# A change to a kernel

A Trainium2 kernel in raw Bass. Each change is traced through the code before it is run; then its result is given, and at the end why.

## The inputs

From the reference program:

~~~python
D_MODEL = 1024
BATCH = 1
SEQ = 1024
DEPTH = 1
DEC_BATCH = 8
DEC_SEQ = 8
PAST_LEN = 8192
PAGE_SIZE = 128
HEAD_DIM = 64
N_RET_HEADS = 8
N_ATT_HEADS = 8
RET_WIDTH = N_RET_HEADS * HEAD_DIM
ATT_WIDTH = N_ATT_HEADS * HEAD_DIM
MIX_WIDTH = RET_WIDTH + ATT_WIDTH
W_IN_COLS = 4 * RET_WIDTH + 3 * ATT_WIDTH
RET_CHUNK = 128
DIL_PATTERNS = ((128, 1), (512, 4), (2048, 16))
MAX_WINDOW = 2048
ATT_BLOCK = 128
N_BUCKETS = 32
MAX_DISTANCE = 2048
ROPE_BASE = 10000.0
D_FF = -(-8 * D_MODEL // (3 * 256)) * 256
NORM_EPS = 1e-6
GN_EPS = 1e-5
kernel_name = 'hymba_retention_dilated_swa_decoder_step'
_drawn_inputs = setup_inputs
def setup_inputs(seed: int = 0) -> dict:
    key = jax.random.key(seed)
    ks = jax.random.split(key, 20)
    f32 = jnp.float32
    L = min(MAX_WINDOW, PAST_LEN)
    nrm = lambda k, shape, s: jax.random.normal(k, shape, f32) * s
    gain = lambda k, shape: 1.0 + 0.05 * jax.random.normal(k, shape, f32)
    return {
        'x_prompt': nrm(ks[0], (BATCH, SEQ, D_MODEL), 1.0),
        'x_sample': nrm(ks[1], (DEC_BATCH, DEC_SEQ, D_MODEL), 1.0),
        'state_ret': nrm(ks[2], (DEPTH, DEC_BATCH, N_RET_HEADS, HEAD_DIM, HEAD_DIM), 1.0),
        'cache_k_win': nrm(ks[3], (DEPTH, DEC_BATCH, L, N_ATT_HEADS, HEAD_DIM), 1.0),
        'cache_v_win': nrm(ks[4], (DEPTH, DEC_BATCH, L, N_ATT_HEADS, HEAD_DIM), 1.0),
        'rel_bias': nrm(ks[5], (N_BUCKETS, N_ATT_HEADS), 0.5),
        'w_in': nrm(ks[6], (DEPTH, D_MODEL, W_IN_COLS), D_MODEL ** -0.5),
        'g_ret': gain(ks[7], (DEPTH, N_RET_HEADS, HEAD_DIM)),
        'w_out': nrm(ks[8], (DEPTH, MIX_WIDTH, D_MODEL), MIX_WIDTH ** -0.5),
        'g_pre_mix': gain(ks[9], (DEPTH, D_MODEL)),
        'g_post_mix': gain(ks[10], (DEPTH, D_MODEL)),
        'g_pre_ffn': gain(ks[11], (DEPTH, D_MODEL)),
        'g_post_ffn': gain(ks[12], (DEPTH, D_MODEL)),
        'w_gu': nrm(ks[13], (DEPTH, D_MODEL, 2 * D_FF), D_MODEL ** -0.5),
        'w_down': nrm(ks[14], (DEPTH, D_FF, D_MODEL), D_FF ** -0.5),
    }
def setup_inputs(seed=0):
    import zlib
    import numpy as np
    out = dict(_drawn_inputs(seed))
    spreads = {}
    factors = {}
    for name, (base, spread) in spreads.items():
        noise = np.random.default_rng([zlib.crc32(name.encode()), seed]).standard_normal(out[name].shape)
        drawn = base * np.exp(spread * noise) if base else spread * noise
        out[name] = __import__('jax').numpy.asarray(drawn.astype(out[name].dtype))
    for name, factor in factors.items():
        out[name] = (out[name] * factor).astype(out[name].dtype)
    return out
~~~

## The kernel

This version passes the check below. Parts that the changes do not touch are left out, as marked.

~~~python
import numpy as np
from contextlib import ExitStack
import concourse.bass as bass
from concourse import mybir
F32 = mybir.dt.float32
F32R = mybir.dt.float32r
ALU = mybir.AluOpType
ACT = mybir.ActivationFunctionType
AXX = mybir.AxisListType.X
D_MODEL, SEQ, DEC_B, DEC_T, PAST = 1024, 1024, 8, 8, 8192
HD, NH, NPAIR = 64, 8, 4
WID = NH * HD
ZC = 7 * WID
L = 2048
D_FF = 2816
NS = DEC_B * DEC_T
NTOK = SEQ + NS
KT = D_MODEL // 128
PT = SEQ // 128
TT = PT + 1
# ... lines 21 to 23 left out
WIDE, REST, STILES = 8, 1536, 11
# ... lines 25 to 36 left out
    rows = np.zeros((N_BUCKETS + 1,) + d.shape, np.float32)
    b = t5_bucket(np.maximum(d, 0))
    for n in range(N_BUCKETS):
        rows[n] = (b == n) & (c > 0)
    rows[N_BUCKETS] = np.where(c > 0, np.log(np.maximum(c, 1)), NEG)
# ... lines 42 to 76 left out
    rows = [16 * p + j for j in range(WIDE)]
    rows += [REST + 16 * (p // 4) + 8 + 2 * (p % 4) + j for j in range(2)]
    rows += [np.where(p < DEC_T, L + p, 10 * L)]
    rows = np.stack(rows)
# ... lines 81 to 88 left out
def spread(ap, shape):
    return ap.unsqueeze(2).broadcast_to(shape)
def known(t, value):
    return isinstance(t, int) and t == value
def in_projection(nc, A, z, h_hi, h_lo, ident):
    GROUPS = ZC // WID
    HK = KT // 2
# ... lines 96 to 99 left out
        sb = lambda n, s, d=F32: ctx.enter_context(nc.sbuf_tensor(n, s, d))
        ps = lambda n, s: ctx.enter_context(nc.psum_tensor(n, s, F32))
        sem = lambda n: nc.alloc_semaphore("p1_" + n)
        w_raw = sb("w_raw", [128, 2, HK, WID])
        w_hi, w_lo = sb("w_hi", [128, 2, KT, WID], F32R), sb("w_lo", [128, 2, KT, WID], F32R)
# ... lines 105 to 112 left out
        x_landed = [sem(f"x_landed{i}") for i in range(2)]
        w_landed = [sem(f"w_landed{i}") for i in range(2)]
# ... lines 115 to 118 left out
        w_hi_ready, w_lo_ready = sem("w_hi_ready"), sem("w_lo_ready")
# ... lines 120 to 174 left out
                def square(t):
                    n = tile_rows(t)
                    act.wait_ge(x_landed[t % 2], 16 * (t // 2 + 1))
                    if t >= 2:
                        act.wait_ge(turned, 2 * (t - 1))
                    act.activation(xn[0:n, t % 2, :], xt[0:n, t % 2, :], ACT.Square,
                                   accum_out=stat[0:n, 0, t:t + 1]).then_inc(squared, 1)
# ... lines 182 to 186 left out
                def evacuate(c, t):
                    n = tile_rows(t)
                    act.wait_ge(z_done, TT * c + t + 1)
                    if not isinstance(c, int) or c > 0 or t >= 3:
                        act.wait_ge(z_stored[t % 3], 48 * c + 16 * (t // 3))
                    act.copy(z_out[128 - n:128, t % 3, :], z_ps[t % 3][128 - n:128, :]).then_inc(z_evac, 1)
# ... lines 193 to 262 left out
                def turn(t):
                    n = tile_rows(t)
                    pe.wait_ge(xn_ready, t + 1)
                    for q in range(2):
                        if t >= 1:
                            pe.wait_ge(hg_ready, 2 * t + q - 1)
                        for k in range(HK):
                            col = (HK * q + k) * 128
                            mm = pe.transpose(t_ps[q][:, k, 0:n], xn[0:n, t % 2, col:col + 128], ident[0:n, 0:n])
                        mm.then_inc(turned, 1)
# ... lines 273 to 300 left out
def by(t):
    return t + 2
def diagonal(t4, par):
    return t4[HD * par:HD * par + HD, :, HD * par:HD * par + HD]
def retention(nc, A, z, mix, ident, state_p, state_s):
    with ExitStack() as ctx:
        sb = lambda n, s, d=F32: ctx.enter_context(nc.sbuf_tensor(n, s, d))
        ps = lambda n, s: ctx.enter_context(nc.psum_tensor(n, s, F32))
        sem = lambda n: nc.alloc_semaphore("p2_" + n)
        zr = sb("zr", [128, 2, 4, NH, HD])
        rope = sb("rope", [128, TT, 2, HD])
        decay, cross = sb("decay", [128, NH, 128]), sb("cross", [128, NPAIR, 128])
        kdec, chunk = sb("kdec", [128, NH]), sb("chunk", [128, NPAIR])
        decay_s, cross_s = sb("decay_s", [NS, NH, NS]), sb("cross_s", [128, NPAIR, NS])
        kdec_s, chunk_s = sb("kdec_s", [NS, NH]), sb("chunk_s", [128, NPAIR])
        bmask = sb("bmask", [NS, DEC_B])
        g_row = sb("g_row", [128, WID])
        t1, t2 = sb("t1", [128, 2 * NH, HD]), sb("t2", [128, 2 * NH, HD])
        qk = sb("qk", [128, 2 * NH, HD])
# ... lines 320 to 322 left out
        kd = sb("kd", [128, NH, HD])
        inT = sb("inT", [128, 2, NPAIR, 128])
        S = sb("S", [128, 2, NPAIR, 128])
        Sg = sb("Sg", [128, NPAIR, 128])
        swish, gate = sb("swish", [128, WID]), sb("gate", [128, WID])
        oc, sq, on = (sb(n, [128, NH, HD]) for n in ("oc", "sq", "on"))
        stat, mhalf = sb("stat2", [128, 5, NH]), sb("mhalf2", [128, NH])
        mixr = sb("mixr", [128, 2, WID])
        S_in = sb("S_in", [128, DEC_B, NPAIR, 128])
        S_out = sb("S_out", [128, DEC_B, NPAIR, HD])
        qdm = sb("qdm", [128, NPAIR, DEC_B * NS])
        vm = sb("vm", [NS, DEC_B, WID])
# ... lines 335 to 341 stand in the diff
                 "oc_ready", "sq_ready", "var_ready", "rstd_ready", "on_ready", "mix_ready")
        (t1_ready, qk_ready, qk_turned, qkT_ready, qd_ready, kd_ready, inner_done, inT_ready, update_done,
         S_ready, Sg_ready, o_done, swish_ready, gate_ready, oc_ready, sq_ready, var_ready, rstd_ready,
         on_ready, mix_ready) = map(sem, names)
        cleared, dve_step, vm_ready, sout_ready = map(sem, ("cleared", "dve_step", "vm_ready", "sout_ready"))
# ... lines 347 to 379 stand in the diff
                                 diagonal(S[:, PT % 2], par)).then_inc(state_stored, 16)
                store(SAMPLE, 0, NS)
                sp.wait_ge(sout_ready, 8)
                for par in range(2):
# ... lines 384 to 391 stand in the diff
                    pool.sem_inc(s, 1)
                pool.memset(mhalf[:, :], -0.5).then_inc(cleared, 1)
                pool.memset(S[:, :, :, :], 0.0).then_inc(cleared, 1)
                pool.memset(kT[:, :, :, :], 0.0).then_inc(cleared, 1)
                pool.memset(qdm[:, :, :], 0.0).then_inc(cleared, 1)
# ... lines 397 to 416 stand in the diff
                def late(t):
                    pool.wait_ge(var_ready, by(t))
                    pool.tensor_tensor(stat[:, 4, :], stat[:, 3, :], mhalf[:, :], ALU.pow).then_inc(rstd_ready, 1)
                    pool.wait_ge(rstd_ready, by(t))
                    pool.tensor_tensor(on[:, :, :], oc[:, :, :], spread(stat[:, 4, :], [128, NH, HD]),
# ... lines 422 to 448 stand in the diff
                    act.copy(qT[:, :, 0:rows], qk_ps[0][:, :, 0:rows])
                    for r in range(2):
                        d = slice(HD * r, HD * r + HD)
                        x = act.copy(kT[d, r, :, 0:rows], qk_ps[1][d, :, 0:rows])
                    x.then_inc(qkT_ready, 1)
# ... lines 454 to 466 stand in the diff
                for s in (qk_ready, qd_ready, inT_ready, S_ready, oc_ready, var_ready, mix_ready):
# ... lines 468 to 481 stand in the diff
                    dve.tensor_tensor(qk[:, :, :], t1[:, :, :], t2[:, :, :], ALU.add).then_inc(qk_ready, 1)
                def scores(t, rows, cross, decay):
                    dve.wait_ge(qkT_ready, by(t))
                    dve.wait_ge(o_done, by(t - 1))
                    q = qT[:, :, 0:rows]
                    if rows == 128:
                        dve.tensor_tensor(qd[:, :, :], q, cross[:, :, :], ALU.mult).then_inc(qd_ready, 1)
# ... lines 489 to 495 left out
                    for r in range(2):
                        x = dve.tensor_tensor(inT[0:rows, r, :, 0:rows], in_ps[r][0:rows, :, 0:rows],
                                              decay[:, r:NH:2, :], ALU.mult)
                    x.then_inc(inT_ready, 1)
                def new_state(t, S_next):
                    dve.wait_ge(update_done, by(t))
                    dve.wait_ge(Sg_ready, by(t))
# ... lines 503 to 545 stand in the diff
                    for r in range(2):
                        rows = slice(HD * r, HD * r + HD)
                        dve.scalar_tensor_tensor(S_out[rows, :, p], S_in[rows, :, p, HD * r:HD * r + HD],
# ... lines 549 to 557 stand in the diff
                    pe.sem_inc(s, 1)
                def turn(t):
                    pe.wait_ge(qk_ready, by(t))
                    pe.wait_ge(qkT_ready, by(t - 1))
                    for g in range(2):
                        for p in range(NPAIR):
                            h = g * NH + 2 * p
                            mm = pe.transpose(qk_ps[g][:, p, :], qk[:, h:h + 2, :].rearrange("t h d -> t (h d)"), ident[:, :])
                    mm.then_inc(qk_turned, 1)
                def inner(t, rows):
                    pe.wait_ge(qkT_ready, by(t))
                    pe.wait_ge(inT_ready, by(t - 1))
                    for p in range(NPAIR):
                        for r in range(2):
# ... lines 572 to 586 stand in the diff
                    for p in range(NPAIR):
                        pe.matmul(o_ps[:, 2 * p:2 * p + 2, :].rearrange("t h d -> t (h d)"), qd[:, p, :], S[:, par, p, :],
                                  start=True, stop=False)
                        for r in range(2):
                            mm = pe.matmul(o_ps[:, 2 * p + r, :], inT[:, r, p, :], zr[:, par, 2, 2 * p + r, :],
# ... lines 592 to 613 stand in the diff
                pe.wait_ge(oc_ready, by(SAMPLE - 1))
                for p in range(NPAIR):
                    for b in range(DEC_B):
                        pe.matmul(o_ps[0:NS, 2 * p:2 * p + 2, :].rearrange("t h d -> t (h d)"),
                                  qdm[:, p, b * NS:b * NS + NS], S_in[:, b, p, :], start=(b == 0), stop=False)
                    for r in range(2):
# ... lines 620 to 625 stand in the diff
    with ExitStack() as ctx:
        sb = lambda n, s, d=F32: ctx.enter_context(nc.sbuf_tensor(n, s, d))
        ps = lambda n, s: ctx.enter_context(nc.psum_tensor(n, s, F32))
        sem = lambda n: nc.alloc_semaphore("p0_" + n)
# ... lines 630 to 636 left out
        rows_done, row_ready, bias_done, bias_ready, stored, rel_t_ready = map(
# ... lines 638 to 679 left out
def prompt_attention(nc, A, z, mix, tab, ident):
    UNITS = 2 * PT
    at = lambda p, u: UNITS * p + u + 3
    with ExitStack() as ctx:
        sb = lambda n, s, d=F32: ctx.enter_context(nc.sbuf_tensor(n, s, d))
        ps = lambda n, s: ctx.enter_context(nc.psum_tensor(n, s, F32))
        sem = lambda n: nc.alloc_semaphore("p3_" + n)
# ... lines 687 to 690 left out
        S, P_T = sb("S3", [128, 2, SEQ]), sb("P_T", [128, 2, PT, 128])
# ... lines 692 to 706 left out
                def load(p):
                    for n, dst in enumerate((q_n[:, :, :], k_n[:, :, :], v_all[:, :, bass.ds(p * 128, 128)])):
                        sp.dma_start(dst, rows[:, :, bass.ds((4 + n) * WID + p * 128, 128)]).then_inc(pair_landed, 16)
                def store(p):
                    sp.wait_ge(O_ready, at(p, UNITS - 1))
                    sp.dma_start(mix[0:SEQ, bass.ds(WID + p * 128, 128)].rearrange("(t p) c -> p t c", p=128),
                                 O[:, :, :]).then_inc(O_stored, 16)
# ... lines 714 to 734 left out
                def evacuate(p, u):
                    nt = u // 2 + 1
                    if nt > 4:
                        act.wait_ge(T_done, at(p, u))
                        act.wait_ge(V_done, at(p, u - 2))
                        act.copy(P_T[:, u % 2, 4:nt, :], T_ps[1][:, 0:nt - 4, :]).then_inc(PT_high, 1)
# ... lines 741 to 783 left out
                def evacuate(p, u):
                    nt = min(u // 2 + 1, 4)
                    dve.wait_ge(T_done, at(p, u))
                    dve.wait_ge(V_done, at(p, u - 2))
                    dve.tensor_copy(P_T[:, u % 2, 0:nt, :], T_ps[0][:, 0:nt, :]).then_inc(PT_low, 1)
# ... lines 789 to 812 left out
                def turn(p, u):
                    pe.wait_ge(P_ready, at(p, u))
                    pe.wait_ge(PT_low, at(p, u - 1))
                    if u > PT:
                        pe.wait_ge(PT_high, high(p, u - 1))
                    for k in range(u // 2 + 1):
                        mm = pe.transpose(T_ps[k // 4][:, k % 4, :], S[:, u % 2, k * 128:k * 128 + 128], ident[:, :])
                    mm.then_inc(T_done, 1)
# ... lines 821 to 847 left out
def sample_attention(nc, A, z, mix, bias_s, ident):
# ... lines 849 to 861 left out
    with ExitStack() as ctx:
        sb = lambda n, s, d=F32: ctx.enter_context(nc.sbuf_tensor(n, s, d))
        ps = lambda n, s: ctx.enter_context(nc.psum_tensor(n, s, F32))
        sem = lambda n: nc.alloc_semaphore("p4_" + n)
# ... lines 866 to 872 left out
        E, P_T = sb("E4", [128, KEYS]), sb("P_T4", [128, STILES, 2, C], F32R)
# ... lines 874 to 880 left out
        K_landed, V_landed, stored = ([sem(f"{n}{i}") for i in range(m)]
                                      for n, m in (("K_landed", 2), ("V_landed", GROUPS), ("stored", 2)))
# ... lines 883 to 894 left out
        with nc.Block() as block:
            @block.sync
            def _(sp):
# ... lines 898 to 921 left out
                def store(b, par):
                    sp.wait_ge(out_ready, by(b))
                    sp.dma_start(mix[bass.ds(SEQ + b * DEC_T, DEC_T), WID:2 * WID], out[:, par, :]).then_inc(stored[par], 16)
# ... lines 925 to 930 stand in the diff
                sp.dma_start(sum_t[:, :], A["c_sum_t"]).then_inc(q_landed, 16)
                load_values(1)
                load_keys(2, 0)
                with sp.Fori(1, DEC_B // 2 - 1) as i:
# ... lines 935 to 1007 left out
                def evacuate(b, par, i):
                    act.wait_ge(sum_done, by(b))
                    act.wait_ge(stored[par], 16 * i + 16)
                    act.copy(out[:, par, :], O_ps[0:DEC_T, :]).then_inc(out_ready, 1)
# ... lines 1012 to 1182 left out
def out_projection(nc, A, mix, x_mid, h_hi, h_lo, ident):
    HK = KT // 2
    w_v = A["w_out"][0].rearrange("(q k p) n -> q p k n", q=4, p=128)
    with ExitStack() as ctx:
# ... lines 1187 to 1196 stand in the diff
        stat, mhalf = sb("stat5", [128, 6]), sb("mhalf5", [128, 1])
# ... lines 1198 to 1205 stand in the diff
         xm_rstd, xn_ready, x_turned, hg_ready, hi_ready, lo_ready) = map(
            sem, ("m_turned", "m_hi_ready", "m_lo_ready", "y_done", "y_squared", "y_mean", "y_rstd", "y_ready", "xm_ready",
                  "xm_squared", "xm_mean", "xm_rstd", "xn_ready", "x_turned", "hg_ready", "hi_ready", "lo_ready"))
        half = lambda t, q: 2 * t + q + 3
        S = PT
        def over_tiles(eng, step):
            step(0, 0)
            step(1, 1)
            with eng.Fori(1, PT // 2) as i:
                for par in range(2):
                    step(2 * i + par, par, i)
            step(S, 0)
        with nc.Block() as block:
            @block.sync
            def _(sp):
# ... lines 1221 to 1228 stand in the diff
                    sp.dma_start(x_mid[bass.ds(t * 128, rows), :], xm[0:rows, par, :]).then_inc(xm_stored[par], 16)
                x_p = A["x_prompt"][0]
                load(0, 0, x_p[0:128, :])
# ... lines 1232 to 1240 stand in the diff
                        load(2 * i + 2 + par, par, x_p[bass.ds(i * 256 + 256 + 128 * par, 128), :])
                        store(2 * i + par, par)
                load(S, 0, A["x_sample"].rearrange("b t d -> (b t) d"), NS)
                store(PT - 2, 0)
# ... lines 1245 to 1249 left out
            def _(pool):
# ... lines 1251 to 1266 left out
                def low(t, n=128):
                    for q in range(2):
                        pool.wait_ge(hi_ready, half(t, q))
                        cut = (slice(None), slice(HK * q, HK * q + HK), bass.ds(t * 128, n))
# ... lines 1271 to 1279 left out
                low(S - 1)
                low(S, NS)
            @block.scalar
            def _(act):
# ... lines 1284 to 1294 stand in the diff
                    act.wait_ge(xm_ready, by(t - 1))
                    act.activation(y[:, :], y_ps[par][:, :], ACT.Square, accum_out=stat[:, 0:1]).then_inc(y_squared, 1)
                def square_x(t, par):
# ... lines 1298 to 1300 left out
                def high(t, n=128):
                    for q in range(2):
                        act.wait_ge(hg_ready, half(t, q))
# ... lines 1304 to 1318 stand in the diff
            def _(dve):
                for s in (m_lo_ready, y_mean, y_ready, xm_mean, xn_ready):
                    dve.sem_inc(s, 1)
                dve.sem_inc(hg_ready, 2)
                dve.wait_ge(g_turned, 1)
# ... lines 1324 to 1333 stand in the diff
                    dve.wait_ge(y_squared, by(t))
                    dve.tensor_scalar(stat[:, 1:2], stat[:, 0:1], 1.0 / D_MODEL, EPS, ALU.mult, ALU.add).then_inc(y_mean, 1)
                    dve.wait_ge(y_rstd, by(t))
                    dve.scalar_tensor_tensor(y[:, :], y_ps[par][:, :], stat[:, 2:3], g_post[:, :], ALU.mult, ALU.mult).then_inc(y_ready, 1)
                def scale_x(t, par):
# ... lines 1339 to 1341 left out
                    dve.tensor_scalar(xn[:, :], xm[:, par, :], stat[:, 5:6], None, ALU.mult).then_inc(xn_ready, 1)
                def gain(t):
                    for q in range(2):
                        dve.wait_ge(x_turned, half(t, q))
                        dve.wait_ge(lo_ready, half(t - 1, q))
                        dve.tensor_tensor(hg[:, q], x_ps[q][:, :, :], spread(gT[:, HK * q:HK * q + HK], [128, HK, 128]),
# ... lines 1348 to 1362 stand in the diff
            def _(pe):
                for s in (m_turned, y_done):
                    pe.sem_inc(s, 1)
                pe.sem_inc(x_turned, 2)
                def turn_mix(t, par, lap):
                    pe.wait_ge(m_landed[par], lap)
# ... lines 1369 to 1372 left out
                def project(t, par):
                    pe.wait_ge(m_lo_ready, by(t))
                    pe.wait_ge(y_ready, by(t - 2)) if (not isinstance(t, int) or t >= 2) else None
                    for c in range(0, D_MODEL, 512):
                        for k in range(KT):
# ... lines 1378 to 1384 stand in the diff
                    pe.wait_ge(xn_ready, by(t))
                    for q in range(2):
                        pe.wait_ge(hg_ready, half(t - 1, q))
                        for k in range(HK):
# ... lines 1389 to 1391 left out
                def step(t, par, i=0):
                    if not known(t, S):
                        lap = 16 if known(t, 0) else 32 if known(t, 1) else 16 * i + 16 + 16 * par
                        turn_mix(t + 1, 1 - par, lap)
                    project(t, par)
                    if not known(t, 0):
                        turn_x(t - 1)
# ... lines 1399 to 1404 left out
def ffn(nc, A, z, h_hi, h_lo, acc):
    HK, SUB, GROUP_D = KT // 2, 2, 2 * TT
# ... lines 1407 to 1413 left out
    with ExitStack() as ctx:
        sb = lambda n, s, d=F32: ctx.enter_context(nc.sbuf_tensor(n, s, d))
        ps = lambda n, s: ctx.enter_context(nc.psum_tensor(n, s, F32))
        sem = lambda n: nc.alloc_semaphore("p6_" + n)
# ... lines 1418 to 1453 left out
                def step(g, par):
                    if known(g, GROUPS):
                        load_down(GROUPS - 1, 2, GROUPS - 1)
                        return
                    if not known(g, 0):
                        load_down(g, 0, g - 1)
                    load_gu(g, 1, 2 * g + 1)
                    if not known(g, GROUPS - 1):
                        load_gu(g, 2, 2 * g + 2)
# ... lines 1463 to 1614 left out
        sb = lambda n, s, d=F32: ctx.enter_context(nc.sbuf_tensor(n, s, d))
        sem = lambda n: nc.alloc_semaphore("p7_" + n)
# ... lines 1617 to 1619 left out
        x_landed, y_stored = ([sem(f"{n}{i}") for i in range(3)] for n in ("x_landed", "y_stored"))
        g_landed, half_set, squared, mean_ready, rstd_ready, scaled, y_ready = map(
            sem, ("g_landed", "half_set", "squared", "mean_ready", "rstd_ready", "scaled", "y_ready"))
        rows = lambda t: slice(128 - tile_rows(t), 128)
# ... lines 1624 to 1627 left out
                def store(t):
                    sp.wait_ge(y_ready, t + 1)
                    out = (A["y_prompt"][0, t * 128:t * 128 + 128, :] if t < PT
                           else A["y_sample"].rearrange("b t d -> (b t) d"))
                    sp.dma_start(out, y[rows(t), t % 3, :]).then_inc(y_stored[t % 3], 16)
# ... lines 1633 to 1683 left out
def hymba_layer(nc, A):
    scratch = lambda n, s: nc.dram_tensor(n, s, F32, kind="Internal").ap()
    z, mix = scratch("z_scratch", [NTOK, ZC]), scratch("mix_scratch", [NTOK, D_MODEL])
# ... lines 1687 to 1708 left out
    A = {n: nc.dram_tensor(n, a.shape, mybir.dt.from_np(a.dtype), kind="ExternalInput").ap() for n, a in arrays.items()}
    for n, shape in OUTPUTS.items():
        A[n] = nc.dram_tensor(n, shape, F32, kind="ExternalOutput").ap()
# ... lines 1712 to 1714 left out
~~~

## The check

Each version is built for the chip and then run in the instruction-level simulator with its race detector on. The run must end, and the outputs must be finite and agree with the reference within bounds. A version can fail by a data race, a semaphore race, a deadlock, NaN or inf, wrong values, a read of memory that it has not written, or a refusal by the build. The simulator fills memory that was never written with NaN and refuses most reads of bytes that still belong to an earlier tile. The race detector takes semaphore waits and drains, with what follows from them, as order. Queue order serves between TensorE's matmuls and transposes, except in the row-tile case below; on another engine it does not order a compute instruction's write after an earlier compute instruction's read, whatever the distance. It also counts as data races, when nothing orders them, two engines on one PSUM bank and 32-partition quadrant, reads included; two matmuls from different row tiles of one tiling mode into one bank and quadrant; and two Pool instructions in which different Q7 cores both read or both write the same 16 partitions, the cores being counted from each operand's start partition. A wait on an engine's compute instruction covers its earlier compute instructions. Most reads of SBUF or PSUM bytes last written under another tensor's name are refused, padding included.

## Change 1, to the kernel above

~~~diff
--- before.py
+++ after.py
@@ -335,7 +335,7 @@
         qk_ps = [ps(f"qk_ps{i}", [128, NPAIR, 128]) for i in range(2)]
         in_ps = [ps(f"in_ps{i}", [128, NPAIR, 128]) for i in range(2)]
         o_ps, su_ps = ps("o_ps", [128, NH, HD]), ps("su_ps", [128, NPAIR, 128])
-        z_landed = [sem(f"z_landed{i}") for i in range(2)]
+        qk_landed, vg_landed = ([sem(f"{n}_landed{i}") for i in range(2)] for n in ("qk", "vg"))
         rope_landed, tab_landed, state_landed = map(sem, ("rope_landed", "tab_landed", "state_landed"))
         names = ("t1_ready", "qk_ready", "qk_turned", "qkT_ready", "qd_ready", "kd_ready", "inner_done",
                  "inT_ready", "update_done", "S_ready", "Sg_ready", "o_done", "swish_ready", "gate_ready",
@@ -347,33 +347,60 @@
         mix_stored = [sem(f"mix_stored{i}") for i in range(2)]
         state_stored = sem("state_stored")
         TABS, SAMPLE = 10, PT
+        def over_tiles(eng, step):
+            step(0, 0)
+            with eng.Fori(0, PT // 2 - 1) as i:
+                step(2 * i + 1, 1, i)
+                step(2 * i + 2, 0, i)
+            step(PT - 1, 1, PT // 2 - 1)
+        def lap(t, par, i):
+            return 16 if known(t, 0) else 16 * i + 32 - 16 * par
+        def next_lap(t, i):
+            return 16 if known(t, 0) else 16 * i + 32
+        def one_sequence(eng, b):
+            shape = [NS, b.stop - b.start, WID]
+            eng.wait_ge(vg_landed[0], 16 * PT // 2 + 16)
+            eng.tensor_tensor(vm[:, b, :], zr[0:NS, 0, 2].rearrange("p h d -> p (h d)").unsqueeze(1).broadcast_to(shape),
+                              spread(bmask[:, b], shape), ALU.mult).then_inc(vm_ready, 1)
         with nc.Block() as block:
             @block.sync
             def _(sp):
-                def load(t, par, rows=128):
-                    sp.dma_start(zr[0:rows, par].rearrange("p a h d -> p (a h d)"),
-                                 z[bass.ds(t * 128, rows), 0:4 * WID]).then_inc(z_landed[par], 16)
+                def load_qk(t, par, rows=128):
+                    sp.dma_start(zr[0:rows, par, 0:2].rearrange("p a h d -> p (a h d)"),
+                                 z[bass.ds(t * 128, rows), 0:2 * WID]).then_inc(qk_landed[par], 16)
+                def load_vg(t, par, rows=128):
+                    sp.dma_start(zr[0:rows, par, 2:4].rearrange("p a h d -> p (a h d)"),
+                                 z[bass.ds(t * 128, rows), 2 * WID:4 * WID]).then_inc(vg_landed[par], 16)
                 def store(t, par, rows=128):
                     sp.wait_ge(mix_ready, by(t))
                     sp.dma_start(mix[bass.ds(t * 128, rows), 0:WID], mixr[0:rows, par, :]).then_inc(mix_stored[par], 16)
-                load(0, 0)
+                load_qk(0, 0)
                 sp.dma_start(rope[:, :, :, :], A["c_rope"]).then_inc(rope_landed, 16)
                 for dst, name in ((kdec, "c_kdec"), (cross, "c_cross"), (decay, "c_decay"), (chunk, "c_chunk"),
                                   (decay_s, "c_decay_s"), (cross_s, "c_cross_s"), (kdec_s, "c_kdec_s"),
                                   (chunk_s, "c_chunk_s"), (bmask, "c_bmask")):
                     sp.dma_start(dst[:], A[name]).then_inc(tab_landed, 16)
                 sp.dma_start(g_row[:, :], A["g_ret"][0].rearrange("h d -> (h d)").partition_broadcast(128)).then_inc(tab_landed, 16)
-                load(1, 1)
+                load_qk(1, 1)
+                load_vg(0, 0)
+                load_vg(1, 1)
                 sp.wait_ge(cleared, 5)
                 for par in range(2):
                     sp.dma_start(S_in[HD * par:HD * par + HD, :, :, HD * par:HD * par + HD],
                                  A["state_ret"][0].rearrange("b (p r) d e -> r d b p e", r=2)[par]).then_inc(state_landed, 16)
-                with sp.Fori(0, PT // 2 - 1) as i:
-                    for par in range(2):
-                        store(2 * i + par, par)
-                        load(2 * i + par + 2, par)
-                store(PT - 2, 0)
-                load(SAMPLE, 0, NS)
+                def step(t, par):
+                    if not known(t, PT - 1):
+                        sp.wait_ge(qk_ready, by(t))
+                        load_qk(t + 2, par, NS if known(t, SAMPLE - 2) else 128)
+                    if not known(t, 0):
+                        store(t - 1, 1 - par)
+                        load_vg(t + 1, 1 - par, NS if known(t, SAMPLE - 1) else 128)
+                step(0, 0)
+                with sp.Fori(0, PT // 2 - 2) as i:
+                    step(2 * i + 1, 1)
+                    step(2 * i + 2, 0)
+                for t in range(PT - 3, PT):
+                    step(t, t % 2)
                 store(PT - 1, 1)
                 for par in range(2):
                     sp.dma_start(state_p.rearrange("(p r) d e -> r d p e", r=2)[par],
@@ -384,8 +411,8 @@
                     sp.dma_start(state_s.rearrange("b (p r) d e -> r d b p e", r=2)[par],
                                  S_out[HD * par:HD * par + HD]).then_inc(state_stored, 16)
                 sp.wait_ge(state_stored, 64)
-                sp.wait_ge(mix_stored[0], 80)
-                sp.wait_ge(mix_stored[1], 64)
+                sp.wait_ge(mix_stored[0], 96)
+                sp.wait_ge(mix_stored[1], 80)
             @block.gpsimd
             def _(pool):
                 for s in (t1_ready, kd_ready, gate_ready, Sg_ready, rstd_ready, on_ready):
@@ -397,20 +424,21 @@
                 pool.memset(S_in[:, :, :, :], 0.0).then_inc(cleared, 1)
                 pool.wait_ge(rope_landed, 16)
                 def cosine(t, par, lap):
-                    pool.wait_ge(z_landed[par], lap)
+                    pool.wait_ge(qk_landed[par], lap)
                     pool.wait_ge(qk_ready, by(t - 1))
                     pool.tensor_tensor(t1[:, :, :], zr[:, par, 0:2].rearrange("p a h d -> p (a h) d"),
                                        rope[:, t, 0, :].unsqueeze(1).broadcast_to([128, 2 * NH, HD]),
                                        ALU.mult).then_inc(t1_ready, 1)
-                def early(t, par, rows, kdec, S_now):
+                def decayed_keys(t, rows, kdec):
                     pool.wait_ge(qk_ready, by(t))
                     pool.wait_ge(update_done, by(t - 1))
                     pool.tensor_tensor(kd[0:rows], qk[0:rows, NH:2 * NH, :], spread(kdec[:, :], [rows, NH, HD]),
                                        ALU.mult).then_inc(kd_ready, 1)
-                    if S_now is not None:
-                        pool.wait_ge(S_ready, by(t - 1))
-                        pool.tensor_tensor(Sg[:, :, :], S_now, spread(chunk[:, :], [128, NPAIR, 128]),
-                                           ALU.mult).then_inc(Sg_ready, 1)
+                def decayed_state(t, par):
+                    pool.wait_ge(S_ready, by(t - 1))
+                    pool.tensor_tensor(Sg[:, :, :], S[:, par], spread(chunk[:, :], [128, NPAIR, 128]),
+                                       ALU.mult).then_inc(Sg_ready, 1)
+                def gain(t):
                     pool.wait_ge(swish_ready, by(t))
                     pool.wait_ge(mix_ready, by(t - 1))
                     pool.tensor_tensor(gate[:, :], swish[:, :], g_row[:, :], ALU.mult).then_inc(gate_ready, 1)
@@ -422,27 +450,32 @@
                                        ALU.mult).then_inc(on_ready, 1)
                 cosine(0, 0, 16)
                 pool.wait_ge(tab_landed, 16 * TABS)
-                with pool.Fori(0, PT // 2) as i:
-                    for par in range(2):
-                        t = 2 * i + par
-                        early(t, par, 128, kdec, S[:, par])
-                        cosine(t + 1, 1 - par, 16 * i + 16 + 16 * par)
-                        late(t)
-                early(SAMPLE, 0, NS, kdec_s, None)
-                pool.tensor_tensor(vm[:, :, :], zr[0:NS, 0, 2].rearrange("p h d -> p (h d)").unsqueeze(1)
-                                   .broadcast_to([NS, DEC_B, WID]), spread(bmask[:, :], [NS, DEC_B, WID]),
-                                   ALU.mult).then_inc(vm_ready, 1)
+                def step(t, par, i=0):
+                    decayed_keys(t, 128, kdec)
+                    cosine(t + 1, 1 - par, next_lap(t, i))
+                    decayed_state(t, par)
+                    if not known(t, 0):
+                        gain(t - 1)
+                        late(t - 1)
+                over_tiles(pool, step)
+                decayed_keys(SAMPLE, NS, kdec_s)
+                gain(PT - 1)
+                late(PT - 1)
+                one_sequence(pool, slice(DEC_B // 2 + 1, DEC_B))
+                gain(SAMPLE)
                 late(SAMPLE)
             @block.scalar
             def _(act):
                 for s in (swish_ready, qkT_ready, sq_ready):
                     act.sem_inc(s, 1)
+                for s in mix_stored:
+                    act.sem_inc(s, 16)
                 act.wait_ge(cleared, 3)
                 def swish_gate(t, par, lap):
-                    act.wait_ge(z_landed[par], lap)
+                    act.wait_ge(vg_landed[par], lap)
                     act.wait_ge(gate_ready, by(t - 1))
                     act.activation(swish[:, :], zr[:, par, 3].rearrange("p h d -> p (h d)"), ACT.Silu).then_inc(swish_ready, 1)
-                def step(t, par, rows):
+                def evacuate(t, rows):
                     act.wait_ge(qk_turned, by(t))
                     act.wait_ge(inner_done, by(t - 1))
                     act.wait_ge(qd_ready, by(t - 1))
@@ -454,13 +487,15 @@
                 def square(t):
                     act.wait_ge(oc_ready, by(t))
                     act.activation(sq[:, :, :], oc[:, :, :], ACT.Square).then_inc(sq_ready, 1)
-                with act.Fori(0, PT // 2) as i:
-                    for par in range(2):
-                        swish_gate(2 * i + par, par, 16 * i + 16)
-                        step(2 * i + par, par, 128)
-                        square(2 * i + par)
+                def step(t, par, i=0):
+                    evacuate(t, 128)
+                    if not known(t, 0):
+                        square(t - 1)
+                    swish_gate(t, par, lap(t, par, i))
+                over_tiles(act, step)
+                evacuate(SAMPLE, NS)
+                square(PT - 1)
                 swish_gate(SAMPLE, 0, 16 * PT // 2 + 16)
-                step(SAMPLE, 0, NS)
                 square(SAMPLE)
             @block.vector
             def _(dve):
@@ -468,14 +503,15 @@
                     dve.sem_inc(s, 1)
                 dve.sem_inc(dve_step, 1)
                 dve.wait_ge(rope_landed, 16)
-                def rotate(t, par, lap):
-                    dve.wait_ge(z_landed[par], lap)
+                def rotate(t, par, lap, steps):
+                    dve.wait_ge(qk_landed[par], lap)
+                    dve.wait_ge(qk_ready, by(t - 1))
                     x = zr[:, par, 0:2].rearrange("p a h d -> p (a h) d")
                     for a, b in ((0, 32), (32, 0)):
                         dve.tensor_tensor(t2[:, :, a:a + 32], x[:, :, b:b + 32],
                                           rope[:, t, 1, a:a + 32].unsqueeze(1).broadcast_to([128, 2 * NH, 32]),
                                           ALU.mult).then_inc(dve_step, 1)
-                    dve.wait_ge(dve_step, 5 * t + 3)
+                    dve.wait_ge(dve_step, steps)
                     dve.wait_ge(t1_ready, by(t))
                     dve.wait_ge(qk_turned, by(t - 1))
                     dve.wait_ge(kd_ready, by(t - 1))
@@ -503,43 +539,45 @@
                     for r in range(2):
                         x = dve.tensor_tensor(diagonal(S_next, r), diagonal(Sg, r), diagonal(su_ps, r), ALU.add)
                     x.then_inc(S_ready, 1)
-                def centre(t, rows):
+                def centre(t, rows, steps):
                     dve.wait_ge(o_done, by(t))
                     dve.tensor_reduce(stat[0:rows, 0, :], o_ps[0:rows], AXX, ALU.add).then_inc(dve_step, 1)
-                    dve.wait_ge(dve_step, 5 * t + 4)
+                    dve.wait_ge(dve_step, steps)
                     dve.tensor_scalar(stat[0:rows, 1, :], stat[0:rows, 0, :], -1.0 / HD, None, ALU.mult).then_inc(dve_step, 1)
-                    dve.wait_ge(dve_step, 5 * t + 5)
+                    dve.wait_ge(dve_step, steps + 1)
                     dve.wait_ge(on_ready, by(t - 1))
                     dve.tensor_tensor(oc[0:rows], o_ps[0:rows], spread(stat[0:rows, 1, :], [rows, NH, HD]),
                                       ALU.add).then_inc(oc_ready, 1)
-                def variance(t):
+                def variance(t, steps):
                     dve.wait_ge(sq_ready, by(t))
                     dve.tensor_reduce(stat[:, 2, :], sq[:, :, :], AXX, ALU.add).then_inc(dve_step, 1)
-                    dve.wait_ge(dve_step, 5 * t + 6)
+                    dve.wait_ge(dve_step, steps)
                     dve.tensor_scalar(stat[:, 3, :], stat[:, 2, :], 1.0 / HD, GN_EPS, ALU.mult, ALU.add).then_inc(var_ready, 1)
                 def finish(t, par, stored):
                     dve.wait_ge(on_ready, by(t))
                     dve.wait_ge(gate_ready, by(t))
-                    if stored is not None:
-                        dve.wait_ge(mix_stored[par], stored)
+                    dve.wait_ge(mix_stored[par], stored)
                     dve.tensor_tensor(mixr[:, par, :], on[:, :, :].rearrange("p h d -> p (h d)"), gate[:, :],
                                       ALU.mult).then_inc(mix_ready, 1)
-                rotate(0, 0, 16)
+                rotate(0, 0, 16, 3)
                 dve.wait_ge(tab_landed, 16 * TABS)
-                def tile(t, par, i, first=False):
+                dve.wait_ge(cleared, 2)
+                def step(t, par, i=0):
+                    rotate(t + 1, 1 - par, next_lap(t, i), 5 if known(t, 0) else 5 * t + 4)
                     scores(t, 128, cross, decay)
+                    if not known(t, 0):
+                        variance(t - 1, 5 * t + 5)
                     new_state(t, S[:, 1 - par])
-                    centre(t, 128)
-                    variance(t)
-                    rotate(t + 1, 1 - par, 16 * i + 16 + 16 * par)
-                    finish(t, par, None if first else 16 * i)
-                dve.wait_ge(cleared, 2)
-                tile(0, 0, 0, True)
-                tile(1, 1, 0, True)
-                with dve.Fori(1, PT // 2) as i:
-                    for par in range(2):
-                        tile(2 * i + par, par, i)
+                    if not known(t, 0):
+                        finish(t - 1, 1 - par, 16 * i + 16)
+                    centre(t, 128, 5 * t + 6)
+                over_tiles(dve, step)
                 scores(SAMPLE, NS, cross_s, decay_s)
+                variance(PT - 1, 5 * PT + 3)
+                finish(PT - 1, 1, 16 * PT // 2)
+                one_sequence(dve, slice(0, DEC_B // 2 + 1))
+                centre(SAMPLE, NS, 5 * PT + 4)
+                variance(SAMPLE, 5 * PT + 6)
                 dve.wait_ge(state_landed, 32)
                 for p in range(NPAIR):
                     dve.wait_ge(update_done, by(SAMPLE) + p)
@@ -549,9 +587,7 @@
                                                  chunk_s[rows, p:p + 1],
                                                  su_ps[rows].rearrange("d a (c e) -> d (a c) e", e=HD),
                                                  ALU.mult, ALU.add).then_inc(sout_ready, 1)
-                centre(SAMPLE, NS)
-                variance(SAMPLE)
-                finish(SAMPLE, 0, 16 * PT // 2)
+                finish(SAMPLE, 0, 16 * PT // 2 + 16)
             @block.tensor
             def _(pe):
                 for s in (qk_turned, inner_done, update_done, o_done):
@@ -572,15 +608,16 @@
                             mm = pe.matmul(in_ps[r][0:rows, p, 0:rows], kT[:, r, p, 0:rows], qT[:, p, 0:rows],
                                            start=True, stop=True)
                     mm.then_inc(inner_done, 1)
-                def tile(t, par):
-                    turn(t)
+                def step(t, par, i=0):
                     inner(t, 128)
+                    pe.wait_ge(vg_landed[par], lap(t, par, i))
                     pe.wait_ge(kd_ready, by(t))
                     pe.wait_ge(S_ready, by(t - 1))
                     for p in range(NPAIR):
                         mm = pe.matmul(su_ps[:, p, :], kd[:, 2 * p:2 * p + 2, :].rearrange("t h d -> t (h d)"),
                                        zr[:, par, 2, 2 * p:2 * p + 2, :].rearrange("t h d -> t (h d)"), start=True, stop=True)
                     mm.then_inc(update_done, 1)
+                    turn(t + 1)
                     pe.wait_ge(qd_ready, by(t))
                     pe.wait_ge(inT_ready, by(t))
                     pe.wait_ge(oc_ready, by(t - 1))
@@ -592,22 +629,9 @@
                                            start=False, stop=(r == 1))
                     mm.then_inc(o_done, 1)
                 pe.wait_ge(cleared, 2)
-                with pe.Fori(0, PT // 2) as i:
-                    for par in range(2):
-                        tile(2 * i + par, par)
-                turn(SAMPLE)
+                turn(0)
+                over_tiles(pe, step)
                 inner(SAMPLE, NS)
-                pe.wait_ge(kd_ready, by(SAMPLE))
-                pe.wait_ge(vm_ready, 1)
-                pe.wait_ge(S_ready, by(PT - 1))
-                for p in range(NPAIR):
-                    if p:
-                        pe.wait_ge(sout_ready, 2 * p)
-                    for r in range(2):
-                        mm = pe.matmul(su_ps[HD * r:HD * r + HD].rearrange("d a (c e) -> d (a c) e", e=HD),
-                                       kd[0:NS, 2 * p + r, :], vm[:, :, HD * (2 * p + r):HD * (2 * p + r + 1)],
-                                       start=True, stop=True)
-                    mm.then_inc(update_done, 1)
                 pe.wait_ge(state_landed, 32)
                 pe.wait_ge(qd_ready, by(SAMPLE))
                 pe.wait_ge(inT_ready, by(SAMPLE))
@@ -620,6 +644,17 @@
                         mm = pe.matmul(o_ps[0:NS, 2 * p + r, :], inT[0:NS, r, p, 0:NS], zr[0:NS, 0, 2, 2 * p + r, :],
                                        start=False, stop=(r == 1))
                 mm.then_inc(o_done, 1)
+                pe.wait_ge(kd_ready, by(SAMPLE))
+                pe.wait_ge(vm_ready, 2)
+                pe.wait_ge(S_ready, by(PT - 1))
+                for p in range(NPAIR):
+                    if p:
+                        pe.wait_ge(sout_ready, 2 * p)
+                    for r in range(2):
+                        mm = pe.matmul(su_ps[HD * r:HD * r + HD].rearrange("d a (c e) -> d (a c) e", e=HD),
+                                       kd[0:NS, 2 * p + r, :], vm[:, :, HD * (2 * p + r):HD * (2 * p + r + 1)],
+                                       start=True, stop=True)
+                    mm.then_inc(update_done, 1)
 def distance_tables(nc, A, tab, bias_s):
     K = N_BUCKETS + 1
     KEYS = STILES * 128
@@ -925,6 +960,7 @@
                 sp.dma_start(q_n[:, :], z[SEQ:NTOK, 4 * WID:5 * WID]).then_inc(q_landed, 16)
                 sp.wait_ge(set_up, 3)
                 load_keys(0, 0)
+                sp.wait_ge(K_landed[0], 48)
                 load_values(0)
                 load_keys(1, 1)
                 sp.dma_start(own[:, :], A["c_own"]).then_inc(q_landed, 16)
@@ -1187,10 +1223,11 @@
         sb = lambda n, s, d=F32: ctx.enter_context(nc.sbuf_tensor(n, s, d))
         ps = lambda n, s: ctx.enter_context(nc.psum_tensor(n, s, F32))
         sem = lambda n: nc.alloc_semaphore("p5_" + n)
-        w_raw = sb("wo_raw", [128, 2, D_MODEL])
+        RAW = 3
+        w_raw = sb("wo_raw", [128, RAW, D_MODEL])
         w_hi, w_lo = sb("wo_hi", [128, KT, D_MODEL], F32R), sb("wo_lo", [128, KT, D_MODEL], F32R)
         m_n, x_n = sb("m_n", [128, 2, D_MODEL]), sb("x_n", [128, 2, D_MODEL])
-        m_hi, m_lo = sb("m_hi", [128, 1, KT, 128], F32R), sb("m_lo", [128, 1, KT, 128], F32R)
+        m_hi, m_lo = sb("m_hi", [128, 2, KT, 128], F32R), sb("m_lo", [128, 2, KT, 128], F32R)
         y, xm, xn = sb("y5", [128, D_MODEL]), sb("xm", [128, 2, D_MODEL]), sb("xn5", [128, D_MODEL])
         hg = sb("hg5", [128, 2, HK, 128])
         g_post, g_rows, gT = sb("g_post", [128, D_MODEL]), sb("g_rows5", [KT, 128]), sb("gT5", [128, KT])
@@ -1198,8 +1235,8 @@
         m_ps = [ps(f"m5_ps{i}", [128, HK, 128]) for i in range(2)]
         x_ps = [ps(f"x5_ps{i}", [128, HK, 128]) for i in range(2)]
         y_ps = [ps(f"y5_ps{i}", [128, D_MODEL]) for i in range(2)]
-        m_landed, x_landed, xm_stored, w_landed = (
-            [sem(f"{n}{i}") for i in range(2)] for n in ("m_landed", "x_landed", "xm_stored", "w_landed"))
+        m_landed, x_landed, xm_stored = ([sem(f"{n}{i}") for i in range(2)] for n in ("m_landed", "x_landed", "xm_stored"))
+        w_landed = [sem(f"w_landed{i}") for i in range(RAW)]
         g_landed, w_hi_ready, w_lo_ready, set_up, g_turned, g_ready = map(
             sem, ("g_landed", "w_hi_ready", "w_lo_ready", "set_up", "g_turned", "g_ready"))
         (m_turned, m_hi_ready, m_lo_ready, y_done, y_squared, y_mean, y_rstd, y_ready, xm_ready, xm_squared, xm_mean,
@@ -1221,8 +1258,9 @@
                 def load(t, par, x_rows, rows=128):
                     if not isinstance(t, int) or t >= 2:
                         sp.wait_ge(m_turned, by(t - 2))
+                    sp.dma_start(m_n[0:rows, par, :], mix[bass.ds(t * 128, rows), :]).then_inc(m_landed[par], 16)
+                    if not isinstance(t, int) or t >= 2:
                         sp.wait_ge(xm_ready, by(t - 2))
-                    sp.dma_start(m_n[0:rows, par, :], mix[bass.ds(t * 128, rows), :]).then_inc(m_landed[par], 16)
                     sp.dma_start(x_n[0:rows, par, :], x_rows).then_inc(x_landed[par], 16)
                 def store(t, par, rows=128):
                     sp.wait_ge(xm_ready, by(t))
@@ -1232,9 +1270,9 @@
                 sp.dma_start(g_rows[:, :], A["g_pre_ffn"][0].rearrange("(k p) -> k p", p=128)).then_inc(g_landed, 16)
                 sp.dma_start(g_post[:, :], A["g_post_mix"][0].partition_broadcast(128)).then_inc(g_landed, 16)
                 for k in range(KT):
-                    if k >= 2:
-                        sp.wait_ge(w_lo_ready, k - 1)
-                    sp.dma_start(w_raw[:, k % 2, :], A["w_out"][0, k * 128:k * 128 + 128, :]).then_inc(w_landed[k % 2], 16)
+                    if k >= RAW:
+                        sp.wait_ge(w_lo_ready, k - RAW + 1)
+                    sp.dma_start(w_raw[:, k % RAW, :], A["w_out"][0, k * 128:k * 128 + 128, :]).then_inc(w_landed[k % RAW], 16)
                 load(1, 1, x_p[128:256, :])
                 with sp.Fori(0, PT // 2 - 1) as i:
                     for par in range(2):
@@ -1284,11 +1322,12 @@
                 for s in (m_hi_ready, y_squared, xm_squared):
                     act.sem_inc(s, 1)
                 act.sem_inc(hi_ready, 2)
-                def mix_high(t):
+                def mix_high(t, par):
                     act.wait_ge(m_turned, by(t))
-                    act.wait_ge(y_done, by(t - 1))
+                    if not isinstance(t, int) or t >= 2:
+                        act.wait_ge(y_done, by(t - 2))
                     for q in range(2):
-                        x = act.copy(m_hi[:, 0, HK * q:HK * q + HK, :], m_ps[q][:, :, :])
+                        x = act.copy(m_hi[:, par, HK * q:HK * q + HK, :], m_ps[q][:, :, :])
                     x.then_inc(m_hi_ready, 1)
                 def square_y(t, par):
                     act.wait_ge(y_done, by(t))
@@ -1304,15 +1343,15 @@
                         act.copy(h_hi[:, HK * q:HK * q + HK, bass.ds(t * 128, n)], hg[:, q, :, 0:n]).then_inc(hi_ready, 1)
                 def step(t, par, i=0):
                     if not known(t, S):
-                        mix_high(t + 1)
+                        mix_high(t + 1, 1 - par)
                     square_y(t, par)
                     if not known(t, 0):
                         high(t - 1)
                     square_x(t, par)
-                mix_high(0)
+                mix_high(0, 0)
                 for k in range(KT):
-                    act.wait_ge(w_landed[k % 2], 16 * (k // 2) + 16)
-                    act.copy(w_hi[:, k, :], w_raw[:, k % 2, :]).then_inc(w_hi_ready, 1)
+                    act.wait_ge(w_landed[k % RAW], 16 * (k // RAW) + 16)
+                    act.copy(w_hi[:, k, :], w_raw[:, k % RAW, :]).then_inc(w_hi_ready, 1)
                 over_tiles(act, step)
                 high(S, NS)
             @block.vector
@@ -1324,10 +1363,10 @@
                 dve.tensor_copy(gT[:, :], x_ps[0][:, 0, 0:KT]).then_inc(g_ready, 1)
                 dve.wait_ge(g_ready, 1)
                 dve.wait_ge(g_landed, 32)
-                def mix_low(t):
+                def mix_low(t, par):
                     dve.wait_ge(m_hi_ready, by(t))
                     for q in range(2):
-                        cut = (slice(None), 0, slice(HK * q, HK * q + HK))
+                        cut = (slice(None), par, slice(HK * q, HK * q + HK))
                         x = dve.tensor_tensor(m_lo[cut], m_ps[q][:, :, :], m_hi[cut].bitcast(F32), ALU.subtract)
                     x.then_inc(m_lo_ready, 1)
                 def scale_y(t, par):
@@ -1348,15 +1387,15 @@
                                           ALU.mult).then_inc(hg_ready, 1)
                 def step(t, par, i=0):
                     if not known(t, S):
-                        mix_low(t + 1)
+                        mix_low(t + 1, 1 - par)
                     scale_y(t, par)
                     if not known(t, 0):
                         gain(t - 1)
                     scale_x(t, par)
-                mix_low(0)
+                mix_low(0, 0)
                 for k in range(KT):
                     dve.wait_ge(w_hi_ready, k + 1)
-                    dve.tensor_tensor(w_lo[:, k, :], w_raw[:, k % 2, :], w_hi[:, k, :].bitcast(F32), ALU.subtract).then_inc(w_lo_ready, 1)
+                    dve.tensor_tensor(w_lo[:, k, :], w_raw[:, k % RAW, :], w_hi[:, k, :].bitcast(F32), ALU.subtract).then_inc(w_lo_ready, 1)
                 over_tiles(dve, step)
                 gain(S)
             @block.tensor
@@ -1378,7 +1417,7 @@
                             if known(t, 0) and c == 0:
                                 pe.wait_ge(w_lo_ready, k + 1)
                             for n, (x, w) in enumerate(((m_hi, w_hi), (m_hi, w_lo), (m_lo, w_hi))):
-                                mm = pe.matmul(y_ps[par][:, c:c + 512], x[:, 0, k, :], w[:, k, c:c + 512],
+                                mm = pe.matmul(y_ps[par][:, c:c + 512], x[:, par, k, :], w[:, k, c:c + 512],
                                                start=(k, n) == (0, 0), stop=(k, n) == (KT - 1, 2))
                     mm.then_inc(y_done, 1)
                 def turn_x(t):
~~~

### Trace

**1. The hunks in order.**
- Retention semaphores: `z_landed` is split into `qk_landed` and `vg_landed`, two of each.
- Helpers: `over_tiles`, `lap`, `next_lap` and `one_sequence` (`vm`, `vm_ready`).
- SP: the `zr` load is split into planes 0:2 and 2:4. The `mix_stored` targets rise by 16.
- Pool: `early` is split, `gain` and `late` run one tile behind, and `vm` is written for sequences 5:8.
- ACT: `mix_stored` is primed by 16 and the steps are reordered.
- DVE: rotation is one tile ahead, variance and finish one behind, with new `dve_step` counts. `vm` is written for 0:5.
- PE: `turn(t + 1)` moves inside the step. The sample's `su_ps` block moves behind its `o_ps` block.
- Sample attention: a wait on `K_landed[0]` is added.
- Output projection: three `w_raw` slots, two `m_hi`/`m_lo` slots, and a split wait in `load`.

**2. Loads and laps.** `over_tiles` runs step 0, then i = 0, 1, 2 giving tiles 1 to 6, then tile 7 with i = 3. `lap` gives tile 1: 16, tile 2: 32, tile 6: 64, tile 7: 64. `next_lap` gives tile 1: 16, tile 2: 32, tile 3: 32, and tile 8: 16*3+32 = 80. SP issues `load_qk` for 2 to 8 (t = 0 to 6) and `load_vg` for 2 to 8 (t = 1 to 7). Parity 0 carries five loads, so 80 is the value for tile 8 on either semaphore. The numbers agree.

**3. May `load_qk(t + 2)` overwrite planes still being read?** It waits for `qk_ready` at `by(t)`. The add that raises this comes after `dve.wait_ge(dve_step, steps)`, covering the `t2` reads, and after `t1_ready`, covering Pool's read. Closed.

**4. May `load_vg(t + 1)` overwrite tile t-1?** `store(t - 1)` first waits for `mix_ready`. That needs `gate_ready` (hence the Silu read) and `on_ready` (hence `oc_ready` and `o_done`, after both PE reads). Closed for the write-after-read direction.

**5. `dve_step`.** It starts at 1. `rotate(0)` makes 3. Step 0: rotate 5, centre 6 and 7, matching 5, 6 and `steps + 1`. Step 1: rotate 9 (5t+4), variance 10, centre 11 and 12. Step 7: 39, 40, 41, 42. The tail: variance(7) 43 = 5*8+3, centre(8) 44 and 45, variance(8) 46. All match; the old per-tile count of five shows that the unprinted part of `scores` adds none.

**6. `mix_stored`.** ACT's 16 is the only increment that can meet `finish(0)`'s 16, because the first store needs `mix_ready`. `finish(6)` asks 64 = 16 + stores 0, 2, 4. `finish(7)` asks 64 = 16 + stores 1, 3, 5. `finish(8)` asks 80. The final waits are 16+5*16 = 96 and 16+4*16 = 80. Right, and each sum needs every increment in it.

**7. Is there a cycle in a middle step t?** `rotate(t+1)` needs `kd_ready` for t, from Pool, which needs `update_done` for t-1. PE's `update_done` for t needs `S_ready` for t-1. `turn(t+1)` needs only that rotation. `scores(t)` needs `qkT_ready` for t and `o_done` for t-1. `variance(t-1)` needs `square(t-1)`, which follows `evacuate(t)`. `finish(t-1)` needs `gain(t-1)` and `late(t-1)`, after `decayed_state(t)`. `centre(t)` comes last. Every edge points to something already issued, so the loop advances.

**8. Reused small buffers.** `stat` row 3 is rewritten by `variance(t-1)` after `finish(t-2)` waited for `on_ready`, hence Pool's power. `sq` is rewritten after `oc_ready` for t, which follows `variance(t-1)` on DVE. `oc` waits on `on_ready`, and ACT's read was met by `sq_ready`. These hold.

**9. The removed PE block.** Before, PE waited for `kd_ready`, `vm_ready` at 1 and `S_ready` ahead of the sample's `o_ps` matmuls. `vm` was computed from `zr[0:NS, 0, 2]`, so `vm_ready` also proved that the sample's values had landed. Now those waits stand after `mm.then_inc(o_done, 1)`. The matmul left in front still reads `zr[0:NS, 0, 2, 2 * p + r, :]`. Does another wait show that `load_vg(8, 0, NS)` has landed?

**10. PE's waits before that read.** PE's own `vg_landed[0]` waits stop at tile 6 with 64; tile 7 uses `vg_landed[1]`. For the sample PE waits on these:
- `qkT_ready` for 8: `evacuate(SAMPLE, NS)`, which ACT runs before `swish_gate(SAMPLE, 0, 80)`.
- `inT_ready` for 7, from the previous tile's `scores`.
- `qd_ready` and `inT_ready` for 8: `scores(SAMPLE, ...)`, which DVE issues before `one_sequence(dve, ...)`. Lines 489 to 495 of `scores` are unprinted, but its printed waits name no value load.
- `oc_ready` for 7: `centre(7)`, in step 7.
- `state_landed` at 32, which counts other DMAs.

The rotation of tile 8 adds only `qk_landed[0]` at 80, a different semaphore and DMA.

**11. Does a roundabout order exist?** SP issues the load after `mix_ready` for 6, which orders its issue, not its arrival. The tail's waits on `vg_landed[0]` at 80 are in `one_sequence` on Pool and DVE and in ACT's `swish_gate`. What follows them (`vm_ready`, `swish_ready`, sample `gate_ready`) is not waited for by PE before the `o_ps` matmuls. Completion of an earlier DMA does not imply a later one's: the Trainium skill's page "DMA: Bandwidth & Descriptors" names the completion semaphore as the ordering a kernel has. So PE's read of `zr[0:64, 0, 2]` and the DMA's write of the same bytes are unordered. If the read wins, it sees tile 6's values.

**12. The moved `su_ps` block.** It waits for `vm_ready` at 2, the total of both halves (0:5 and 5:8, disjoint). `S_ready` for 7 releases `su_ps`; `sout_ready` paces p. DVE's `centre(SAMPLE)` precedes its state updates and needs only `o_done`, so no cycle arises. Closed.

**13. Output projection.** `w_raw`: k = 3 waits `w_lo_ready` at 1, so slot 0's readers are done, `w_lo` following `w_hi`; the lap for k = 7 is 16*2+16 = 48, slot 1's third load. `m_hi` slot t%2 was last read by `project(t-2)`, and `mix_high` waits `y_done` at `by(t - 2)`; `mix_low` follows through `m_hi_ready`. PE reads after `m_lo_ready`. In `load`, `m_n` needs `m_turned`, and `x_n` still gets `xm_ready` first. Growth is 12 KiB per partition; the total cannot be formed from the printed lines.

**14. Sample attention.** `sp.wait_ge(K_landed[0], 48)` only delays later loads. The number of DMAs in `load_keys` is unprinted.

**15. Weighing.** The one finding is step 11. It exists on every schedule as an absent order, so a detector should report it irrespective of arrival time. Wrong sample outputs would be a later symptom of the same fault. A data race on `zr` in the sample's retention output is the forecast.

Verdict before the run: it fails with a data race (chance of passing: 5 in 100).

### Result

The version failed with a data race.

~~~text
RaceCondition: Single-core race (core 0)
READ(zr) without proper synchronization with prior op WRITE(zr) that updates p2_vg_landed0 to 80, but this READ only waited on p2_vg_landed0 >= 64 since its last clear or decrement (112 increments before that are not counted). The prior op is SDMA packets on HWDGE queue of SP (qSPDynamicHW) engines 0,1,2,3,4,5,6,7,8,9,10,11,12,13,14,15 (#125 on engine 0).
Prior Instruction I-1683 :  SP DMACopy out=[dt.float32@zr_set+1024:[[4096, 64], [1, 1024]]] in=[dt.float32@z_scratch_set+3671040:[[3584, 64], [1, 1024]]] queue=qSPDynamicHW mode=Copy oob_is_err=True cce_op=AluOpType.bypass single_packet=False ant_dge_precooked=False  update:S[p2_vg_landed0]+=16
Current Instruction I-2401 :  PE Matmult out=[dt.float32@o_ps_set:[[512, 64], [1, 64]]] in=[dt.float32@zr_set+1024:[[4096, 64], [1, 64]], dt.float32@inT_set:[[1024, 64], [1, 64]]] start_tensor_calc=False stop_tensor_calc=False tile_size=(64, 64) tile_position=(0, 0) 
~~~

## Trying a fix

Steps 9 to 11 found this. The read is PE's `I-2401` of `zr`, the write SP's `I-1683`, which brings `p2_vg_landed0` to 80; PE waited only for 64. A wait by PE on that semaphore at 80, before the sample's `o_ps` matmuls, keeps the moved block.

~~~diff
--- before.py
+++ after.py
@@ -633,4 +633,5 @@
                 over_tiles(pe, step)
                 inner(SAMPLE, NS)
+                pe.wait_ge(vg_landed[0], 16 * PT // 2 + 16)
                 pe.wait_ge(state_landed, 32)
                 pe.wait_ge(qd_ready, by(SAMPLE))
~~~

The wait asks 80, the sum of all five parity 0 value loads, so no partial count can meet it. SP issues the fifth after `mix_ready` of tile 6, which needs nothing from PE's tail, so no cycle arises. The other readers of the sample's planes already wait for 80. No memory is added. What remains is a second fault hidden by this one, in unprinted lines or in the output projection's new slots. Chance of passing: 88 in 100.

The patched version passed the check.

The run confirms that this single added wait orders the sample's values before PE reads them; the patched version was not run on a chip. It cures the fault and keeps the split load and the moved block. Standing ahead of the whole `o_ps` block, it also holds back the `qdm` by `S_in` matmuls, which read no values; the same wait placed inside that block, just before the `for r in range(2):` whose matmuls read `zr`, would order those reads too (not run). The output projection's hunks were not tested alone.

## Why change 1 failed

The deciding rule, from the Trainium skill's "DMA: Bandwidth & Descriptors", is that a DMA's data has landed only when its full semaphore increment has arrived. Before the change one DMA filled all four planes, so `rotate`'s wait on `z_landed[0]` already covered the values through `qkT_ready`, as `vm_ready` also did. After the change neither path covers the values before PE's read, so a chip could read tile 6's values there (not run).

The trace in hindsight. The forecast was right, and by the true cause; steps 9 to 11 decided it. Two uses of "only" are too strong. In step 7 `turn(t + 1)` also waits for `qkT_ready` of t, which `inner(t)` has already waited for. In step 12 `centre(SAMPLE)` also waits for `on_ready` of 7, which `finish(PT - 1, ...)` has already waited for, and `variance(SAMPLE, ...)` with its `sq_ready` wait stands before the state updates too. Step 10 left lines of `scores` unprinted, and step 5 inferred that they add no `dve_step`; the pass of the patched version, which adds just one wait, is consistent with that. The pass also settles, for the simulator, the cycle checks of steps 7 and 12, and it shows that the wait for 48 of step 14 is met; the `load_keys` count itself stays unprinted.

To carry over. When one load is split over two semaphores and blocks are reordered, list for each reader of the second half, the tail's included, the wait that reaches that load's own full count, made by the reader's engine itself or passed on to it through another engine's semaphore; a wait that used to cover the whole row may now prove only the other half.
